# A change to a kernel

A Trainium2 kernel in Tile. Each change is traced through the code before it is run; then its result is given, and at the end why.

## The inputs

From the reference program:

~~~python
D_MODEL = 1024
BATCH = 1
SEQ = 256
DEPTH = 1
HEAD_DIM = 64
MOBA_HEADS = D_MODEL // 128
MOBA_WIDTH = MOBA_HEADS * HEAD_DIM
DIFF_HEADS = D_MODEL // 256
DIFF_QK_WIDTH = DIFF_HEADS * 2 * HEAD_DIM
DIFF_VDIM = 2 * HEAD_DIM
DIFF_WIDTH = DIFF_HEADS * DIFF_VDIM
MIX_WIDTH = MOBA_WIDTH + DIFF_WIDTH
IN_WIDTH = 4 * MOBA_WIDTH + 2 * DIFF_QK_WIDTH + 2 * DIFF_WIDTH
MOBA_BLOCK = 256
MOBA_TOPK = 3
MOBA_QCHUNK = 32
DIFF_QBLOCK = 128
NORM_EPS = 1e-6
NEG_INF = -1e30
kernel_name = "hymba_moba_diffattn_alibi_block"
_drawn_inputs = setup_inputs
def setup_inputs(seed: int = 0) -> dict:
    key = jax.random.key(seed)
    ks = jax.random.split(key, 13)
    f32 = jnp.float32
    nrm = lambda k, shape: jax.random.normal(k, shape, dtype=f32)
    return {
        "x": nrm(ks[0], (BATCH, SEQ, D_MODEL)),
        "norm_g": 1.0 + 0.02 * nrm(ks[1], (DEPTH, D_MODEL)),
        "w_in": nrm(ks[2], (DEPTH, D_MODEL, IN_WIDTH)) * D_MODEL ** -0.5,
        "moba_q_norm": 1.0 + 0.02 * nrm(ks[3], (DEPTH, HEAD_DIM)),
        "moba_k_norm": 1.0 + 0.02 * nrm(ks[4], (DEPTH, HEAD_DIM)),
        "diff_q_norm": 1.0 + 0.02 * nrm(ks[5], (DEPTH, HEAD_DIM)),
        "diff_k_norm": 1.0 + 0.02 * nrm(ks[6], (DEPTH, HEAD_DIM)),
        "lambda_q1": 0.1 * nrm(ks[7], (DEPTH, HEAD_DIM)),
        "lambda_k1": 0.1 * nrm(ks[8], (DEPTH, HEAD_DIM)),
        "lambda_q2": 0.1 * nrm(ks[9], (DEPTH, HEAD_DIM)),
        "lambda_k2": 0.1 * nrm(ks[10], (DEPTH, HEAD_DIM)),
        "diff_subln": 1.0 + 0.02 * nrm(ks[11], (DEPTH, DIFF_VDIM)),
        "w_out": nrm(ks[12], (DEPTH, MIX_WIDTH, D_MODEL)) * MIX_WIDTH ** -0.5,
    }
def setup_inputs(seed=0):
    import zlib
    import numpy as np
    out = dict(_drawn_inputs(seed))
    spreads = {}
    factors = {'norm_g': 4.009,
     'moba_q_norm': 8.0,
     'moba_k_norm': 8.0,
     'diff_q_norm': 8.0,
     'diff_k_norm': 8.0,
     'lambda_q1': 25.992,
     'lambda_k1': 40.624,
     'lambda_q2': 21.78,
     'lambda_k2': 32.977,
     'diff_subln': 24.467}
    for name, (base, spread) in spreads.items():
        noise = np.random.default_rng([zlib.crc32(name.encode()), seed]).standard_normal(out[name].shape)
        drawn = base * np.exp(spread * noise) if base else spread * noise
        out[name] = __import__('jax').numpy.asarray(drawn.astype(out[name].dtype))
    for name, factor in factors.items():
        out[name] = (out[name] * factor).astype(out[name].dtype)
    return out
~~~

## The kernel

This version passes the check below. Lines that stand in the diff are not repeated here, as marked.

~~~python
from contextlib import ExitStack
import concourse.bass as bass
import concourse.tile as tile
from concourse import mybir
from concourse.masks import make_identity
from concourse._compat import with_exitstack
F32 = mybir.dt.float32
F32R = mybir.dt.float32r
I32 = mybir.dt.int32
AF = mybir.ActivationFunctionType
ALU = mybir.AluOpType
AX = mybir.AxisListType
P = 128
S = 256
D = 1024
KT = D // P
EPS = 1e-6
NEG = -1e34
FLT_MAX = 3.4e38
# ... lines 20 to 25 stand in the diff
    tc: tile.TileContext,
    x: bass.AP,
    xw: bass.AP,
    w: bass.AP,
    small: bass.AP,
    lam: bass.AP,
    out: bass.AP,
):
    nc = tc.nc
    const = ctx.enter_context(tc.tile_pool(name="const", bufs=1))
    raw_pool = ctx.enter_context(tc.tile_pool(name="raw", bufs=3))
# ... lines 37 to 58 stand in the diff
    ident = const.tile([P, P], F32, name="ident")
    make_identity(nc, ident)
    dist = const.tile([P, S], F32, name="dist")
    nc.gpsimd.iota(dist, pattern=[[1, S]], base=-P, channel_multiplier=-1,
                   allow_small_or_imprecise_dtypes=True)
    nc.gpsimd.affine_select(out=dist, in_=dist, pattern=[[-1, S]], compare_op=ALU.is_ge,
                            fill=NEG, base=P, channel_multiplier=1)
    bias = []
    for h in range(8):
        b = const.tile([P, S], F32, name=f"bias{h}")
        nc.gpsimd.tensor_scalar(out=b, in0=dist, scalar1=2.0 ** -(h + 1), scalar2=None, op0=ALU.mult)
        bias.append(b)
    kbd = [const.tile([P, 4, 2, S], F32R, name=f"kbd{i}") for i in range(2)]
    for t in kbd:
        nc.gpsimd.memset(t[0:64, :, 1, :].bitcast(F32), 0.0)
        nc.gpsimd.memset(t[64:128, :, 0, :].bitcast(F32), 0.0)
    xhi = const.tile([P, KT, S], F32R, name="xhi")
    xlo = const.tile([P, KT, S], F32R, name="xlo")
    def split_x(kt):
        src = first[kt][:, 0:S]
# ... lines 79 to 89 stand in the diff
        nc.vector.tensor_tensor(out=a, in0=a, in1=y, op=ALU.mult)
        nc.vector.scalar_tensor_tensor(out=y, in0=a, scalar=N2, in1=y, op0=ALU.add, op1=ALU.mult)
        nc.vector.scalar_tensor_tensor(out=a, in0=m, scalar=-0.5, in1=y, op0=ALU.mult, op1=ALU.mult)
        nc.vector.tensor_tensor(out=a, in0=a, in1=y, op=ALU.mult)
        if c is not None:
            nc.vector.tensor_tensor(out=y, in0=y, in1=c, op=ALU.mult)
# ... lines 96 to 411 stand in the diff
    x = np.ascontiguousarray(f["x"][0])
    w_in, w_out = f["w_in"][0], f["w_out"][0]
# ... lines 414 to 424 stand in the diff
    arrays = {"x": x, "xw": xw, "w": np.concatenate(pieces, 0), "small": small, "lam": np.tile(lam, (P, 1))}
    return {k: np.ascontiguousarray(v) for k, v in arrays.items()}
def kernel(**inputs):
    import concourse.bacc as _bacc
    import concourse.tile as _tile
    from concourse.bass_utils import run_bass_kernel_spmd as _run
    arrays = _layout(inputs)
    nc = _bacc.Bacc("TRN2", target_bir_lowering=False, num_devices=1)
    args = [nc.dram_tensor(n, a.shape, mybir.dt.from_np(a.dtype), kind="ExternalInput").ap()
            for n, a in arrays.items()]
    args.append(nc.dram_tensor("out", (S, D), F32, kind="ExternalOutput").ap())
    with _tile.TileContext(nc) as tc:
        kernel_body(tc, *args)
    r = _run(nc, [arrays], core_ids=[0])
    return r.results[0]["out"].reshape(1, S, D)
~~~

## The check

Each version is built for the chip and then run in the instruction-level simulator with its race detector on. The run must end, and the outputs must be finite and agree with the reference within bounds. A version can fail by a data race, a semaphore race, a deadlock, NaN or inf, wrong values, a read of memory that it has not written, or a refusal by the build. The simulator fills memory that was never written with NaN and refuses most reads of bytes that still belong to an earlier tile. Tile gives a tile its slot at its first write; tiles of one tag take their slots in the order in which the code first writes them, while other ready work may be reordered; a deadlock over slots is found when the kernel is built.

## Change 1, to the kernel above

~~~diff
--- before.py
+++ after.py
@@ -20,6 +20,23 @@
 MAGIC = float(0x5F1FFFF9)
 N1, N2 = 0.703952253, 0.703952253 * 2.38924456
 LAMBDA_INIT = 0.2
+LOAD_AHEAD, SPLIT_AHEAD = 16, 8
+CHUNKS = ["mg", "dq", "dk", "mq", "mk", "dv", "mv", "dg"]
+GAIN = {"mq": 8, "mk": 9, "dq": 10, "dk": 11, "subln": 12}
+PASSES = ((0, 0), (0, 1), (1, 0))
+MAPS = ((0, 0, S), (1, S, S), (0, 2 * S, P), (1, 2 * S + P, P))
+PLAN = {
+    16: ["post dq"], 21: ["T dq"],
+    24: ["post dk"], 29: ["T dk"], 30: ["rb"],
+    32: ["post mq"], 33: ["S d0"], 36: ["S d1"], 38: ["T mq"],
+    39: ["S d2"],
+    40: ["post mk"], 42: ["S d3"],
+    46: ["T mk"],
+    48: ["post dv"], 49: ["AT d0"], 50: ["AV d0", "S m0"], 51: ["AT d1"], 52: ["AV d1", "norm d"],
+    53: ["S m1"], 55: ["AT m0"],
+    56: ["post mv", "S m2"], 58: ["AV m0", "AT m1", "T d"], 59: ["S m3"], 60: ["AV m1"], 62: ["AT m2"], 63: ["AV m2"],
+    65: ["AT m3"], 66: ["AV m3", "mix m"], 70: ["T m"],
+}
 @with_exitstack
 def kernel_body(
     ctx: ExitStack,
@@ -37,22 +54,22 @@
     wsp = ctx.enter_context(tc.tile_pool(name="wsp", bufs=6))
     work = ctx.enter_context(tc.tile_pool(name="work", bufs=2))
     stat = ctx.enter_context(tc.tile_pool(name="stat", bufs=3))
-    ps_proj = ctx.enter_context(tc.tile_pool(name="ps_proj", bufs=4, space=bass.MemoryType.PSUM))
-    ps_att = ctx.enter_context(tc.tile_pool(name="ps_att", bufs=2, space=bass.MemoryType.PSUM))
+    psum = ctx.enter_context(tc.tile_pool(name="psum", bufs=8, space=bass.MemoryType.PSUM))
+    ctx.enter_context(tc.manual_schedule(engines={mybir.EngineType.PE}))
+    def bank(name):
+        return psum.tile([P, 512], F32, tag="ps", name=name)
+    def tile768(name):
+        return work.tile([P, 768], F32, tag="p768", bufs=8, name=name)
     sm = const.tile([P, 16], F32, name="sm")
     first = []
     for kt in range(KT):
-        t = work.tile([P, 768], F32, tag="p768", bufs=8, name="first")
+        t = tile768("first")
         nc.sync.dma_start(out=t, in_=xw[kt])
         first.append(t)
         if kt == 0:
             nc.sync.dma_start(out=sm, in_=small)
     xn = const.tile([P, 2, D], F32, name="xn")
-    for t in range(2):
-        nc.sync.dma_start(out=xn[:, t], in_=x[t * P:(t + 1) * P])
     lv = const.tile([P, 2, 2, 64], F32, name="lv")
-    PIECE = {"dq": (0, 1), "dk": (2, 3), "mq": (4, 5), "mk": (6, 7), "dv": (8, 9), "mv": (10, 11),
-             "dg": (12, 13), "o0m": (14,), "o0d": (15,), "o1m": (16,), "o1d": (17,)}
     warm = const.tile([P, 2], F32, name="warm")
     nc.vector.memset(warm, 0.0)
     nc.scalar.activation(out=warm, in_=warm, func=AF.Sigmoid)
@@ -79,11 +96,10 @@
         nc.scalar.activation(out=xhi[:, kt], in_=src, func=AF.Copy, scale=sm[:, kt:kt + 1])
         nc.vector.scalar_tensor_tensor(out=xlo[:, kt], in0=src, scalar=sm[:, kt:kt + 1],
                                        in1=xhi[:, kt].bitcast(F32), op0=ALU.mult, op1=ALU.subtract)
-    def rsqrt_scaled(m, n, c=None):
+    def rsqrt_scaled(m, n, c, f):
         y = stat.tile([P, n], F32, tag="ny", name="ny")
         a = stat.tile([P, n], F32, tag="na", name="na")
         q = stat.tile([P, n], F32, tag="nq", name="nq")
-        f = stat.tile([P, n], F32, tag="nf", name="nf")
         nc.vector.tensor_scalar(out=y.bitcast(I32), in0=m.bitcast(I32), scalar1=-0.5, scalar2=MAGIC,
                                 op0=ALU.mult, op1=ALU.add)
         nc.vector.scalar_tensor_tensor(out=a, in0=m, scalar=-N1, in1=y, op0=ALU.mult, op1=ALU.mult)
@@ -96,316 +112,331 @@
         nc.vector.tensor_scalar(out=q, in0=a, scalar1=1.5, scalar2=2.5, op0=ALU.mult, op1=ALU.add)
         nc.vector.tensor_tensor(out=q, in0=q, in1=a, op=ALU.mult)
         nc.vector.scalar_tensor_tensor(out=f, in0=q, scalar=1.875, in1=y, op0=ALU.add, op1=ALU.mult)
-        return f
     r = const.tile([P, 2], F32, name="r")
     r2 = const.tile([P, 2], F32, name="r2")
+    rk = const.tile([P, 2, 8], F32, name="rk")
     rq = const.tile([P, 2, 8], F32, name="rq")
-    rk = const.tile([P, 2, 8], F32, name="rk")
     rb = const.tile([P, S], F32, name="rb")
     def row_stats():
         ssx = const.tile([P, 4], F32, name="ssx")
         for t in range(2):
             for c in range(2):
-                junk = work.tile([P, 512], F32, tag="tmp", bufs=4, name="junk")
+                junk = tile768("junk")[:, 0:512]
                 nc.scalar.activation(out=junk, in_=xn[:, t, c * 512:(c + 1) * 512], func=AF.Square,
                                      accum_out=ssx[:, 2 * t + c:2 * t + c + 1])
         m = const.tile([P, 2], F32, name="mx")
         nc.vector.tensor_reduce(out=m, in_=ssx.rearrange("p (t c) -> p t c", c=2), axis=AX.X, op=ALU.add)
         nc.vector.tensor_scalar(out=m, in0=m, scalar1=1.0 / D, scalar2=EPS, op0=ALU.mult, op1=ALU.add)
-        nc.vector.tensor_copy(out=r, in_=rsqrt_scaled(m, 2))
+        rsqrt_scaled(m, 2, None, r)
         nc.vector.scalar_tensor_tensor(out=r2, in0=r, scalar=1.0 / 64, in1=r, op0=ALU.mult, op1=ALU.mult)
-        ps = ps_proj.tile([P, 512], F32, tag="proj", name="rb_ps")
-        for t in range(2):
-            nc.tensor.transpose(ps[:, t * P:(t + 1) * P], r[:, t:t + 1].to_broadcast([P, P]), ident)
-        nc.scalar.activation(out=rb, in_=ps[:, 0:S], func=AF.Copy)
         rbc = r.unsqueeze(2).to_broadcast([P, 2, 8])
         nc.vector.tensor_copy(out=rk, in_=rbc)
         nc.vector.tensor_scalar(out=rq, in0=rbc, scalar1=0.125, scalar2=None, op0=ALU.mult)
-    raws = {}
-    def load_w(name):
-        for i, pc in enumerate(PIECE[name]):
-            t = raw_pool.tile([P, 2048], F32, tag="raw", name=f"w_{name}{i}")
-            nc.sync.dma_start(out=t, in_=w[pc])
-            raws[name, i] = t
-    def split_w(src, half):
-        sl = src[:, half * 1024:(half + 1) * 1024]
+    def row_bcast():
+        ps = bank("rb_ps")
+        for t in range(2):
+            nc.tensor.transpose(ps[:, t * P:(t + 1) * P], r[:, t:t + 1].to_broadcast([P, P]), ident)
+        nc.scalar.activation(out=rb, in_=ps[:, 0:S], func=AF.Copy)
+    nlam = const.tile([P, 1], F32, name="nlam")
+    def lambdas():
+        nc.sync.dma_start(out=lv.rearrange("p a b d -> p (a b d)"), in_=lam)
+        lsum = const.tile([P, 2], F32, name="lsum")
+        lprod = const.tile([P, 2, 64], F32, name="lprod")
+        nc.vector.tensor_tensor(out=lprod, in0=lv[:, :, 0, :], in1=lv[:, :, 1, :], op=ALU.mult)
+        nc.vector.tensor_reduce(out=lsum, in_=lprod, axis=AX.X, op=ALU.add)
+        lexp = const.tile([P, 2], F32, name="lexp")
+        nc.scalar.activation(out=lexp, in_=lsum, func=AF.Exp)
+        nc.vector.scalar_tensor_tensor(out=nlam, in0=lexp[:, 1:2], scalar=LAMBDA_INIT, in1=lexp[:, 0:1],
+                                       op0=ALU.subtract, op1=ALU.subtract)
+    raws, pieces = {}, {}
+    def load_w(i):
+        t = raw_pool.tile([P, 2048], F32, tag="raw", name=f"w{i}")
+        nc.sync.dma_start(out=t, in_=w[i])
+        raws[i] = t
+    def split_w(i):
         hi = wsp.tile([P, 1024], F32R, tag="whi", name="whi")
         lo = wsp.tile([P, 1024], F32R, tag="wlo", name="wlo")
-        nc.scalar.activation(out=hi, in_=sl, func=AF.Copy)
-        nc.vector.tensor_tensor(out=lo, in0=sl, in1=hi.bitcast(F32), op=ALU.subtract)
-        return hi, lo
-    def proj_nat(name):
-        load_w(name)
-        acc = [ps_proj.tile([P, 512], F32, tag="proj", name=f"acc_{name}{t}") for t in range(2)]
-        for i in range(2):
-            for half in range(2):
-                hi, lo = split_w(raws[name, i], half)
-                for j in range(2):
-                    kt = i * 4 + half * 2 + j
-                    c = slice(j * 512, (j + 1) * 512)
-                    for t in range(2):
-                        ts = slice(t * P, (t + 1) * P)
-                        nc.tensor.matmul(acc[t], lhsT=xhi[:, kt, ts], rhs=hi[:, c], start=kt == 0, stop=False)
-                        nc.tensor.matmul(acc[t], lhsT=xhi[:, kt, ts], rhs=lo[:, c], start=False, stop=False)
-                        nc.tensor.matmul(acc[t], lhsT=xlo[:, kt, ts], rhs=hi[:, c], start=False,
-                                         stop=kt == KT - 1)
-        return acc
-    def proj_first():
-        big = [ps_att.tile([P, 1024], F32, tag="att", name=f"acc_first{t}") for t in range(2)]
-        acc = [big[m // 2][:, (m % 2) * 512:(m % 2) * 512 + S] for m in range(4)]
-        for i in range(KT // 2):
-            hi = wsp.tile([P, 1024], F32R, tag="whi", name="whi")
-            lo = wsp.tile([P, 1024], F32R, tag="wlo", name="wlo")
+        if i < 4:
             for j in range(2):
-                kt = 2 * i + j
-                split_x(kt)
-                src, o = first[kt][:, S:768], j * 512
-                nc.scalar.activation(out=hi[:, o:o + 512], in_=src, func=AF.Copy)
-                nc.vector.tensor_tensor(out=lo[:, o:o + 512], in0=src, in1=hi[:, o:o + 512].bitcast(F32),
-                                        op=ALU.subtract)
-                for m in range(4):
-                    c = slice(o + m * P, o + (m + 1) * P)
-                    nc.tensor.matmul(acc[m], lhsT=hi[:, c], rhs=xhi[:, kt], start=kt == 0, stop=False)
-                    nc.tensor.matmul(acc[m], lhsT=hi[:, c], rhs=xlo[:, kt], start=False, stop=False)
-                    nc.tensor.matmul(acc[m], lhsT=lo[:, c], rhs=xhi[:, kt], start=False, stop=kt == KT - 1)
-        return acc
-    def proj_T_m(name, m):
-        if m == 0:
-            load_w(name)
-        hi, lo = split_w(raws[name, m // 2], m % 2)
-        acc = ps_proj.tile([P, 512], F32, tag="proj", name=f"acc_{name}{m}")
-        for kt in range(KT):
+                src, o = first[2 * i + j][:, S:768], slice(j * 512, (j + 1) * 512)
+                split_x(2 * i + j)
+                nc.scalar.activation(out=hi[:, o], in_=src, func=AF.Copy)
+                nc.vector.tensor_tensor(out=lo[:, o], in0=src, in1=hi[:, o].bitcast(F32), op=ALU.subtract)
+        else:
+            h = (i % 2) * 1024
+            sl = raws[(i - 4) // 2][:, h:h + 1024]
+            nc.scalar.activation(out=hi, in_=sl, func=AF.Copy)
+            nc.vector.tensor_tensor(out=lo, in0=sl, in1=hi.bitcast(F32), op=ALU.subtract)
+        pieces[i] = (hi, lo)
+    acc = {}
+    def unit_nat(name, kt, piece):
+        if kt == 0:
+            acc[name] = [bank(f"acc_{name}{t}") for t in range(2)]
+        wp = pieces[piece]
+        c = slice((kt % 2) * 512, (kt % 2) * 512 + 512)
+        for t in range(2):
+            ts = slice(t * P, (t + 1) * P)
+            for i, (a, b) in enumerate(PASSES):
+                nc.tensor.matmul(acc[name][t], lhsT=(xhi, xlo)[a][:, kt, ts], rhs=wp[b][:, c],
+                                 start=kt == 0 and i == 0, stop=kt == KT - 1 and i == 2)
+    def unit_T(name, u, piece):
+        m, half = u // 2, u % 2
+        if half == 0:
+            acc[name, m] = bank(f"acc_{name}{m}")
+        wp = pieces[piece]
+        for kt in range(half * 4, half * 4 + 4):
             c = slice(kt * P, (kt + 1) * P)
-            nc.tensor.matmul(acc[:, 0:S], lhsT=hi[:, c], rhs=xhi[:, kt], start=kt == 0, stop=False)
-            nc.tensor.matmul(acc[:, 0:S], lhsT=hi[:, c], rhs=xlo[:, kt], start=False, stop=False)
-            nc.tensor.matmul(acc[:, 0:S], lhsT=lo[:, c], rhs=xhi[:, kt], start=False, stop=kt == KT - 1)
-        return acc[:, 0:S]
-    def qk_post(acc, gain, is_q):
+            for i, (a, b) in enumerate(PASSES):
+                nc.tensor.matmul(acc[name, m][:, 0:S], lhsT=wp[a][:, c], rhs=(xhi, xlo)[b][:, kt],
+                                 start=kt == 0 and i == 0, stop=kt == KT - 1 and i == 2)
+    def T_banks(nat):
+        res = []
+        for t in range(2):
+            ps = bank("T_ps")
+            for b in range(4):
+                nc.tensor.transpose(ps[:, b * P:(b + 1) * P], nat[t][:, b * P:(b + 1) * P], ident)
+            res.append(ps)
+        return res
+    nat, qk = {}, {}
+    def post_qk(name):
         ss = stat.tile([P, 2, 8], F32, tag="ss", name="ss")
+        m = stat.tile([P, 16], F32, tag="m", name="m")
         for t in range(2):
             sq = work.tile([P, 512], F32, tag="tmp", bufs=4, name="sq")
-            nc.scalar.activation(out=sq, in_=acc[t], func=AF.Square)
+            nc.scalar.activation(out=sq, in_=acc[name][t], func=AF.Square)
             nc.vector.tensor_reduce(out=ss[:, t], in_=sq.rearrange("p (h d) -> p h d", d=64), axis=AX.X,
                                     op=ALU.add)
-        m = stat.tile([P, 16], F32, tag="m", name="m")
-        for t in range(2):
             nc.vector.tensor_scalar(out=m[:, 8 * t:8 * t + 8], in0=ss[:, t], scalar1=r2[:, t:t + 1], scalar2=EPS,
                                     op0=ALU.mult, op1=ALU.add)
-        f = rsqrt_scaled(m, 16, (rq if is_q else rk).rearrange("p t h -> p (t h)"))
-        f = f.rearrange("p (t h) -> p t h", t=2)
-        ps = ps_att.tile([P, 1024], F32, tag="att", name="qkT_ps")
+        f = stat.tile([P, 16], F32, tag="f", name="f")
+        rsqrt_scaled(m, 16, (rq if name[1] == "q" else rk).rearrange("p t h -> p (t h)"), f)
+        nat[name] = []
         for t in range(2):
             qn = work.tile([P, 512], F32, tag="tmp", bufs=4, name="qn")
             nc.vector.tensor_tensor(out=qn.rearrange("p (h d) -> p h d", d=64),
-                                    in0=acc[t].rearrange("p (h d) -> p h d", d=64),
-                                    in1=f[:, t].unsqueeze(2).to_broadcast([P, 8, 64]), op=ALU.mult)
-            for pr in range(4):
-                nc.tensor.transpose(ps[:, pr * S + t * P:pr * S + (t + 1) * P], qn[:, pr * P:(pr + 1) * P], ident)
-        if is_q:
-            hi = work.tile([P, 4, S], F32R, tag="thi", name="qhi")
-            lo = work.tile([P, 4, S], F32R, tag="tlo", name="qlo")
-            nc.scalar.activation(out=hi.rearrange("p a b -> p (a b)"), in_=ps, func=AF.Copy, scale=gain)
-            nc.vector.scalar_tensor_tensor(out=lo.rearrange("p a b -> p (a b)"), in0=ps, scalar=gain,
-                                           in1=hi.rearrange("p a b -> p (a b)").bitcast(F32),
-                                           op0=ALU.mult, op1=ALU.subtract)
-            return hi, lo
-        for c in range(2):
-            rows = slice(c * 64, (c + 1) * 64)
-            src = ps[rows].rearrange("p (a b) -> p a b", a=4)
-            nc.scalar.activation(out=kbd[0][rows, :, c, :], in_=src, func=AF.Copy, scale=gain[rows])
-            nc.vector.scalar_tensor_tensor(out=kbd[1][rows, :, c, :], in0=src, scalar=gain[rows],
-                                           in1=kbd[0][rows, :, c, :].bitcast(F32),
-                                           op0=ALU.mult, op1=ALU.subtract)
-        return kbd
-    def v_post(acc):
-        hi = work.tile([P, 2, 512], F32R, tag="vhi", bufs=1, name="vhi")
-        lo = work.tile([P, 2, 512], F32R, tag="vlo", bufs=1, name="vlo")
-        for t in range(2):
-            nc.scalar.activation(out=hi[:, t], in_=acc[t], func=AF.Copy, scale=r[:, t:t + 1])
-            nc.vector.scalar_tensor_tensor(out=lo[:, t], in0=acc[t], scalar=r[:, t:t + 1],
-                                           in1=hi[:, t].bitcast(F32), op0=ALU.mult, op1=ALU.subtract)
-        return hi, lo
-    MAPS = [(0, 0, S), (1, S, S), (0, 2 * S, P), (1, 2 * S + P, P)]
-    def softmax_pair(pr, q, k, biases):
-        qhi, qlo = q
-        khi, klo = k
-        ps = ps_att.tile([P, 1024], F32, tag="att", name="s_ps")
-        for o, n, qs, ks in ((0, 512, slice(P, 2 * P), slice(0, S)), (512, 256, slice(0, P), slice(0, P))):
-            ops = ((qhi, khi), (qhi, klo), (qlo, khi))
-            for i, (a, b) in enumerate(ops):
-                nc.tensor.matmul(ps[:, o:o + n], lhsT=a[:, pr, qs], rhs=b[:, pr, :, ks],
+                                    in0=acc[name][t].rearrange("p (h d) -> p h d", d=64),
+                                    in1=f[:, 8 * t:8 * t + 8].unsqueeze(2).to_broadcast([P, 8, 64]), op=ALU.mult)
+            nat[name].append(qn)
+    def T_qk(name):
+        gain = sm[:, GAIN[name]:GAIN[name] + 1]
+        banks = T_banks(nat[name])
+        if name[1] == "q":
+            qk[name] = [work.tile([P, 4, S], F32R, tag=t, name=name) for t in ("thi", "tlo")]
+            rows = [(slice(0, P), [t for t in qk[name]])]
+        else:
+            qk[name] = kbd
+            rows = [(slice(c * 64, c * 64 + 64), [t[:, :, c] for t in kbd]) for c in range(2)]
+        for t in range(2):
+            ts = slice(t * P, (t + 1) * P)
+            for rs, (hi, lo) in rows:
+                src = banks[t][rs].rearrange("p (a b) -> p a b", a=4)
+                nc.scalar.activation(out=hi[rs, :, ts], in_=src, func=AF.Copy, scale=gain[rs])
+                nc.vector.scalar_tensor_tensor(out=lo[rs, :, ts], in0=src, scalar=gain[rs],
+                                               in1=hi[rs, :, ts].bitcast(F32), op0=ALU.mult, op1=ALU.subtract)
+    vv = {}
+    def post_v(name):
+        vv[name] = work.tile([P, 2, 512], F32, tag="v", name=name)
+        for t in range(2):
+            nc.scalar.activation(out=vv[name][:, t], in_=acc[name][t], func=AF.Copy, scale=r[:, t:t + 1])
+    probs, sums = {}, {}
+    def scores(g, pr):
+        qt, biases = ("dq", (bias[2 * pr + 1],) * 2) if g == "d" else ("mq", (bias[2 * pr], bias[2 * pr + 1]))
+        ps = [bank("s1_ps"), bank("s0_ps")]
+        for o, n, qs, ks in ((0, 512, slice(P, S), slice(0, S)), (1, 256, slice(0, P), slice(0, P))):
+            for i, (a, b) in enumerate(PASSES):
+                nc.tensor.matmul(ps[o][:, 0:n], lhsT=qk[qt][a][:, pr, qs], rhs=kbd[b][:, pr, :, ks],
                                  start=i == 0, stop=i == 2)
-        p = work.tile([P, 768], F32, tag="p768", bufs=8, name="p")
+        p = tile768("p")
         mx = stat.tile([P, 4], F32, tag="mx", name="nmax")
-        sm_ = stat.tile([P, 4], F32, tag="sums", name="sums")
+        sums[g, pr] = stat.tile([P, 4], F32, tag="sums", bufs=6, name="sums")
         for i, (c, o, n) in enumerate(MAPS):
-            nc.vector.tensor_tensor_reduce(out=p[:, o:o + n], in0=ps[:, o:o + n], in1=biases[c][:, S - n:],
-                                           scale=-1.0, scalar=3.0e38, op0=ALU.add, op1=ALU.min,
-                                           accum_out=mx[:, i:i + 1])
+            nc.vector.tensor_tensor_reduce(out=p[:, o:o + n], in0=ps[o // 512][:, o % 512:o % 512 + n],
+                                           in1=biases[c][:, S - n:], scale=-1.0, scalar=3.0e38,
+                                           op0=ALU.add, op1=ALU.min, accum_out=mx[:, i:i + 1])
         for i, (c, o, n) in enumerate(MAPS):
             nc.scalar.activation(out=p[:, o:o + n], in_=p[:, o:o + n], func=AF.Exp, scale=-1.0,
-                                 bias=mx[:, i:i + 1], accum_out=sm_[:, i:i + 1])
+                                 bias=mx[:, i:i + 1], accum_out=sums[g, pr][:, i:i + 1])
+        if g == "m":
+            for t in range(2):
+                nc.vector.reciprocal(out=mrs[:, t, 2 * pr:2 * pr + 2], in_=sums[g, pr][:, 2 - 2 * t:4 - 2 * t])
+            probs[g, pr] = [(p[:, h * S:(h + 1) * S], p[:, 512 + h * P:512 + (h + 1) * P]) for h in range(2)]
+            return
         rs = stat.tile([P, 4], F32, tag="rs", name="rs")
-        nc.vector.reciprocal(out=rs, in_=sm_)
-        return p, rs
-    def probs_T(heads):
-        ps = ps_att.tile([P, 1024], F32, tag="att", name="aT_ps")
-        for h, (a1, a0) in enumerate(heads):
-            nc.tensor.transpose(ps[:, h * S:h * S + P], a0, ident)
-            nc.tensor.transpose(ps[:, h * S + P:(h + 1) * S], a1[:, 0:P], ident)
-            nc.tensor.transpose(ps[:, 512 + h * P:512 + (h + 1) * P], a1[:, P:S], ident)
-        hi = work.tile([P, 768], F32R, tag="athi", name="athi")
-        lo = work.tile([P, 768], F32R, tag="atlo", name="atlo")
-        nc.scalar.activation(out=hi, in_=ps[:, 0:768], func=AF.Copy)
-        nc.vector.tensor_tensor(out=lo, in0=ps[:, 0:768], in1=hi.bitcast(F32), op=ALU.subtract)
-        return hi, lo
-    PASSES = ((0, 0), (0, 1), (1, 0))
-    mg_acc = proj_first()
-    row_stats()
-    gT = const.tile([P, 4, S], F32, name="gT")
-    for m in range(4):
-        nc.vector.tensor_tensor(out=gT[:, m], in0=mg_acc[m], in1=rb, op=ALU.mult)
-    for c in range(2):
-        sg = work.tile([P, 512], F32, tag="tmp", bufs=4, name="sg")
-        gv = gT.rearrange("p a b -> p (a b)")[:, c * 512:(c + 1) * 512]
-        nc.scalar.activation(out=sg, in_=gv, func=AF.Sigmoid)
-        nc.gpsimd.tensor_tensor(out=gv, in0=gv, in1=sg, op=ALU.mult)
-    nc.sync.dma_start(out=lv.rearrange("p a b d -> p (a b d)"), in_=lam)
-    lsum = const.tile([P, 2], F32, name="lsum")
-    lprod = const.tile([P, 2, 64], F32, name="lprod")
-    nc.vector.tensor_tensor(out=lprod, in0=lv[:, :, 0, :], in1=lv[:, :, 1, :], op=ALU.mult)
-    nc.vector.tensor_reduce(out=lsum, in_=lprod, axis=AX.X, op=ALU.add)
-    lexp = const.tile([P, 2], F32, name="lexp")
-    nc.scalar.activation(out=lexp, in_=lsum, func=AF.Exp)
-    nlam = const.tile([P, 1], F32, name="nlam")
-    nc.vector.scalar_tensor_tensor(out=nlam, in0=lexp[:, 1:2], scalar=LAMBDA_INIT, in1=lexp[:, 0:1],
-                                   op0=ALU.subtract, op1=ALU.subtract)
-    dq = qk_post(proj_nat("dq"), sm[:, 10:11], True)
-    dk = qk_post(proj_nat("dk"), sm[:, 11:12], False)
-    dA = []
-    for h in range(4):
-        if h % 2 == 0:
-            apair = work.tile([P, 768], F32, tag="p768", bufs=8, name="A")
-        sl = bias[2 * h + 1]
-        p, rs = softmax_pair(h, dq, dk, (sl, sl))
-        nr = stat.tile([P, 2], F32, tag="nr", name="nr")
-        nc.vector.tensor_tensor(out=nr, in0=rs.rearrange("p (a b) -> p a b", b=2)[:, :, 1],
-                                in1=nlam.to_broadcast([P, 2]), op=ALU.mult)
-        o = (h % 2) * 384
+        nc.vector.reciprocal(out=rs, in_=sums[g, pr])
+        rs2 = rs.rearrange("p (a b) -> p a b", b=2)
+        cf = stat.tile([P, 2], F32, tag="cf", name="cf")
+        nc.vector.scalar_tensor_tensor(out=cf, in0=rs2[:, :, 1], scalar=nlam,
+                                       in1=sums[g, pr].rearrange("p (a b) -> p a b", b=2)[:, :, 0],
+                                       op0=ALU.mult, op1=ALU.mult)
+        for t in range(2):
+            nc.vector.tensor_copy(out=drs[:, t, pr:pr + 1], in_=rs[:, 2 - 2 * t:3 - 2 * t])
+        if pr % 2 == 0:
+            probs[g, pr // 2] = []
+            probs["A"] = tile768("A")
+        o = (pr % 2) * 384
+        seg = []
         for i, (off, n) in enumerate(((0, S), (2 * S, P))):
-            nc.vector.tensor_scalar(out=p[:, off + n:off + 2 * n], in0=p[:, off + n:off + 2 * n],
-                                    scalar1=nr[:, i:i + 1], scalar2=None, op0=ALU.mult)
-            nc.vector.scalar_tensor_tensor(out=apair[:, o:o + n], in0=p[:, off:off + n],
-                                           scalar=rs[:, 2 * i:2 * i + 1], in1=p[:, off + n:off + 2 * n],
-                                           op0=ALU.mult, op1=ALU.add)
+            a = probs["A"][:, o:o + n]
+            nc.vector.scalar_tensor_tensor(out=a, in0=p[:, off + n:off + 2 * n], scalar=cf[:, i:i + 1],
+                                           in1=p[:, off:off + n], op0=ALU.mult, op1=ALU.add)
+            seg.append(a)
             o += n
-        dA.append((apair[:, (h % 2) * 384:(h % 2) * 384 + S], apair[:, (h % 2) * 384 + S:(h % 2) * 384 + 384]))
-    dv = v_post(proj_nat("dv"))
-    d_ps = None
-    for hp in range(2):
-        at = probs_T(dA[2 * hp:2 * hp + 2])
-        if d_ps is None:
-            d_ps = ps_att.tile([P, 1024], F32, tag="att", name="d_ps")
-        for hh in range(2):
-            h = 2 * hp + hh
-            c = slice(h * P, (h + 1) * P)
-            for t in range(2):
-                o = d_ps[:, t * 512 + h * P:t * 512 + (h + 1) * P]
-                blocks = [(0, hh * S + t * P)] + ([(1, 512 + hh * P)] if t else [])
-                for bi, (kt, off) in enumerate(blocks):
-                    for i, (ai, vi) in enumerate(PASSES):
-                        nc.tensor.matmul(o, lhsT=at[ai][:, off:off + P], rhs=dv[vi][:, kt, c],
-                                         start=bi == 0 and i == 0, stop=bi == len(blocks) - 1 and i == 2)
-    dss = stat.tile([P, 8], F32, tag="dss", name="dss")
-    for t in range(2):
-        sq = work.tile([P, 512], F32, tag="tmp", bufs=4, name="dsq")
-        nc.scalar.activation(out=sq, in_=d_ps[:, t * 512:(t + 1) * 512], func=AF.Square)
-        nc.vector.tensor_reduce(out=dss[:, 4 * t:4 * t + 4], in_=sq.rearrange("p (h d) -> p h d", d=P),
-                                axis=AX.X, op=ALU.add)
-    dm = stat.tile([P, 8], F32, tag="dm", name="dm")
-    nc.vector.tensor_scalar(out=dm, in0=dss, scalar1=1.0 / P, scalar2=EPS, op0=ALU.mult, op1=ALU.add)
-    dmc = stat.tile([P, 8], F32, tag="dmc", name="dmc")
-    nc.vector.tensor_scalar(out=dmc, in0=dm, scalar1=FLT_MAX, scalar2=None, op0=ALU.min)
-    fin = stat.tile([P, 8], F32, tag="fin", name="fin")
-    nc.vector.tensor_scalar(out=fin, in0=dm, scalar1=FLT_MAX, scalar2=1.0 - LAMBDA_INIT, op0=ALU.is_le,
-                            op1=ALU.mult)
-    df = rsqrt_scaled(dmc, 8, fin)
+        probs[g, pr // 2].append(tuple(seg))
+    pT = {}
+    def probs_T(g, hp):
+        ps = [bank("aT_ps"), bank("aT_ps")]
+        for h, (a1, a0) in enumerate(probs[g, hp]):
+            nc.tensor.transpose(ps[0][:, h * S:h * S + P], a0, ident)
+            nc.tensor.transpose(ps[0][:, h * S + P:(h + 1) * S], a1[:, 0:P], ident)
+            nc.tensor.transpose(ps[1][:, h * P:(h + 1) * P], a1[:, P:S], ident)
+        t = work.tile([P, 768], F32, tag="pT", bufs=3, name="pT")
+        nc.scalar.activation(out=t[:, 0:512], in_=ps[0], func=AF.Copy)
+        nc.vector.tensor_copy(out=t[:, 512:768], in_=ps[1][:, 0:256])
+        pT[g, hp] = t
+    o_ps = {}
+    def attend(g, hp):
+        if hp == 0:
+            o_ps[g] = [bank(f"{g}o_ps") for _ in range(2)]
+        n, v, at = (P, vv["dv"], pT[g, hp]) if g == "d" else (64, vv["mv"], pT[g, hp])
+        for t in range(2):
+            for hh in range(2):
+                c = slice((2 * hp + hh) * n, (2 * hp + hh + 1) * n)
+                nc.tensor.matmul(o_ps[g][t][:, c], lhsT=at[:, hh * S + t * P:hh * S + (t + 1) * P],
+                                 rhs=v[:, 0, c], start=True, stop=t == 0)
+                if t:
+                    nc.tensor.matmul(o_ps[g][t][:, c], lhsT=at[:, 512 + hh * P:512 + (hh + 1) * P],
+                                     rhs=v[:, 1, c], start=False, stop=True)
+    drs = const.tile([P, 2, 4], F32, name="drs")
+    mrs = const.tile([P, 2, 8], F32, name="mrs")
     dT = const.tile([P, 4, S], F32, name="dT")
-    dT_ps = ps_att.tile([P, 1024], F32, tag="att", name="dT_ps")
-    for t in range(2):
-        dn = work.tile([P, 512], F32, tag="tmp", bufs=4, name="dn")
-        nc.vector.tensor_tensor(out=dn.rearrange("p (h d) -> p h d", d=P),
-                                in0=d_ps[:, t * 512:(t + 1) * 512].rearrange("p (h d) -> p h d", d=P),
-                                in1=df[:, 4 * t:4 * t + 4].unsqueeze(2).to_broadcast([P, 4, P]), op=ALU.mult)
-        for h in range(4):
-            nc.tensor.transpose(dT_ps[:, h * S + t * P:h * S + (t + 1) * P], dn[:, h * P:(h + 1) * P], ident)
-    nc.scalar.activation(out=dT.rearrange("p a b -> p (a b)"), in_=dT_ps, func=AF.Copy, scale=sm[:, 12:13])
-    mq = qk_post(proj_nat("mq"), sm[:, 8:9], True)
-    mk = qk_post(proj_nat("mk"), sm[:, 9:10], False)
-    mP = []
-    for pr in range(4):
-        p, rs = softmax_pair(pr, mq, mk, (bias[2 * pr], bias[2 * pr + 1]))
-        for i, (c, o, n) in enumerate(MAPS):
-            nc.vector.tensor_scalar(out=p[:, o:o + n], in0=p[:, o:o + n], scalar1=rs[:, i:i + 1], scalar2=None,
-                                    op0=ALU.mult)
-        mP.append([(p[:, 0:S], p[:, 512:640]), (p[:, S:2 * S], p[:, 640:768])])
-    mv = v_post(proj_nat("mv"))
+    def norm_d():
+        ss = stat.tile([P, 2, 4], F32, tag="dss", name="dss")
+        for t in range(2):
+            sq = tile768("dsq")[:, 0:512]
+            nc.scalar.activation(out=sq, in_=o_ps["d"][t], func=AF.Square)
+            nc.vector.tensor_reduce(out=ss[:, t], in_=sq.rearrange("p (h d) -> p h d", d=P), axis=AX.X, op=ALU.add)
+        ssf, drf = ss.rearrange("p t h -> p (t h)"), drs.rearrange("p t h -> p (t h)")
+        m = stat.tile([P, 8], F32, tag="dm", name="dm")
+        mc = stat.tile([P, 8], F32, tag="dmc", name="dmc")
+        fin = stat.tile([P, 8], F32, tag="fin", name="fin")
+        f = stat.tile([P, 8], F32, tag="df", name="df")
+        nc.vector.tensor_tensor(out=m, in0=ssf, in1=drf, op=ALU.mult)
+        nc.vector.tensor_tensor(out=m, in0=m, in1=drf, op=ALU.mult)
+        nc.vector.tensor_scalar(out=m, in0=m, scalar1=1.0 / P, scalar2=EPS, op0=ALU.mult, op1=ALU.add)
+        nc.vector.tensor_scalar(out=mc, in0=m, scalar1=FLT_MAX, scalar2=None, op0=ALU.min)
+        nc.vector.tensor_scalar(out=fin, in0=m, scalar1=FLT_MAX, scalar2=1.0 - LAMBDA_INIT, op0=ALU.is_le,
+                                op1=ALU.mult)
+        nc.vector.tensor_tensor(out=fin, in0=fin, in1=drf, op=ALU.mult)
+        rsqrt_scaled(mc, 8, fin, f)
+        nat["d"] = []
+        for t in range(2):
+            dn = tile768("dn")[:, 0:512]
+            nc.vector.tensor_tensor(out=dn.rearrange("p (h d) -> p h d", d=P),
+                                    in0=o_ps["d"][t].rearrange("p (h d) -> p h d", d=P),
+                                    in1=f[:, 4 * t:4 * t + 4].unsqueeze(2).to_broadcast([P, 4, P]), op=ALU.mult)
+            nat["d"].append(dn)
+    def T_d():
+        for t, ps in enumerate(T_banks(nat["d"])):
+            nc.scalar.activation(out=dT[:, :, t * P:(t + 1) * P], in_=ps.rearrange("p (a b) -> p a b", a=4),
+                                 func=AF.Copy, scale=sm[:, GAIN["subln"]:GAIN["subln"] + 1])
+    gm = const.tile([P, 2, 512], F32, name="gm")
+    def gate_m():
+        for t in range(2):
+            sg = tile768("sg")[:, 0:512]
+            nc.scalar.activation(out=sg, in_=acc["mg"][t], func=AF.Sigmoid, scale=r[:, t:t + 1])
+            nc.vector.scalar_tensor_tensor(out=gm[:, t], in0=acc["mg"][t], scalar=r[:, t:t + 1], in1=sg,
+                                           op0=ALU.mult, op1=ALU.mult)
     mix = {}
-    mix["m"] = [work.tile([P, 4, S], F32R, tag=t, name="mixm") for t in ("thi", "tlo")]
-    for pr in range(4):
-        at = probs_T(mP[pr])
-        o_ps = ps_att.tile([P, 1024], F32, tag="att", name="o_ps")
-        o0 = o_ps[:, 0:512]
-        o1 = o0.rearrange("p (h q) -> p h q", h=2)[:, :, P:S]
-        c = slice(pr * P, (pr + 1) * P)
-        for i, (ai, vi) in enumerate(PASSES):
-            nc.tensor.matmul(o0, lhsT=mv[vi][:, 0, c], rhs=at[ai][:, 0:512], start=i == 0, stop=False)
-        for i, (ai, vi) in enumerate(PASSES):
-            nc.tensor.matmul(o1, lhsT=mv[vi][:, 1, c], rhs=at[ai][:, 512:768], start=False, stop=i == 2)
-        mm = work.tile([P, S], F32, tag="mm", bufs=4, name="mm")
-        for c in range(2):
-            rows = slice(c * 64, (c + 1) * 64)
-            nc.vector.tensor_tensor(out=mm[rows], in0=o_ps[rows, c * S:(c + 1) * S], in1=gT[rows, pr],
-                                    op=ALU.mult)
-        nc.scalar.activation(out=mix["m"][0][:, pr], in_=mm, func=AF.Copy)
-        nc.gpsimd.tensor_tensor(out=mix["m"][1][:, pr], in0=mm, in1=mix["m"][0][:, pr].bitcast(F32),
-                                op=ALU.subtract)
-    mix["d"] = [work.tile([P, 4, S], F32R, tag=t, name="mixd") for t in ("thi", "tlo")]
-    for h in range(4):
-        acc = proj_T_m("dg", h)
+    def mix_tiles(g):
+        mix[g] = [work.tile([P, 4, S], F32R, tag=t, name="mix" + g) for t in ("thi", "tlo")]
+    def mix_m():
+        nat["m"] = []
+        for t in range(2):
+            nc.gpsimd.tensor_tensor(out=gm[:, t].rearrange("p (h d) -> p h d", d=64),
+                                    in0=gm[:, t].rearrange("p (h d) -> p h d", d=64),
+                                    in1=mrs[:, t].unsqueeze(2).to_broadcast([P, 8, 64]), op=ALU.mult)
+            mn = tile768("mn")[:, 0:512]
+            nc.vector.tensor_tensor(out=mn, in0=o_ps["m"][t], in1=gm[:, t], op=ALU.mult)
+            nat["m"].append(mn)
+    def T_m():
+        mix_tiles("m")
+        for t, ps in enumerate(T_banks(nat["m"])):
+            ts = slice(t * P, (t + 1) * P)
+            src = ps.rearrange("p (a b) -> p a b", a=4)
+            hi, lo = mix["m"]
+            nc.scalar.activation(out=hi[:, :, ts], in_=src, func=AF.Copy)
+            nc.vector.tensor_tensor(out=lo[:, :, ts], in0=src, in1=hi[:, :, ts].bitcast(F32), op=ALU.subtract)
+    def gate_d(h):
+        if h == 0:
+            mix_tiles("d")
+        a = acc["dg", h][:, 0:S]
+        hi, lo = [t[:, h] for t in mix["d"]]
         z = work.tile([P, S], F32, tag="mm", bufs=4, name="z")
-        nc.vector.tensor_tensor(out=z, in0=acc, in1=rb, op=ALU.mult)
         sg = work.tile([P, S], F32, tag="mm", bufs=4, name="sgd")
+        nc.vector.tensor_tensor(out=z, in0=a, in1=rb, op=ALU.mult)
         nc.scalar.activation(out=sg, in_=z, func=AF.Sigmoid)
         nc.vector.tensor_tensor(out=z, in0=z, in1=dT[:, h], op=ALU.mult)
         nc.vector.tensor_tensor(out=z, in0=z, in1=sg, op=ALU.mult)
-        nc.scalar.activation(out=mix["d"][0][:, h], in_=z, func=AF.Copy)
-        nc.vector.tensor_tensor(out=mix["d"][1][:, h], in0=z, in1=mix["d"][0][:, h].bitcast(F32),
-                                op=ALU.subtract)
-    oacc = {(c, t): ps_proj.tile([P, 512], F32, tag="proj", name=f"oacc{c}{t}") for c in range(2) for t in range(2)}
-    order = [("m", 0), ("m", 1), ("d", 0), ("d", 1)]
-    for gi, (grp, c) in enumerate(order):
-        name = f"o{c}{grp}"
-        load_w(name)
-        for half in range(2):
-            hi, lo = split_w(raws[name, 0], half)
-            for j in range(2):
-                kt = half * 2 + j
-                cs = slice(j * 512, (j + 1) * 512)
-                first = gi < 2 and kt == 0
-                last = gi >= 2 and kt == 3
+        nc.scalar.activation(out=hi, in_=z, func=AF.Copy)
+        nc.gpsimd.tensor_tensor(out=lo, in0=z, in1=hi.bitcast(F32), op=ALU.subtract)
+    def unit_out(u, piece):
+        gi, kt = u // 4, u % 4
+        g, c = "ddmm"[gi], gi % 2
+        if gi < 2 and kt == 0:
+            acc["o", c] = [bank(f"oacc{c}{t}") for t in range(2)]
+        wp = pieces[piece]
+        cs = slice((kt % 2) * 512, (kt % 2) * 512 + 512)
+        for t in range(2):
+            ts = slice(t * P, (t + 1) * P)
+            for i, (a, b) in enumerate(PASSES):
+                nc.tensor.matmul(acc["o", c][t], lhsT=mix[g][a][:, kt, ts], rhs=wp[b][:, cs],
+                                 start=gi < 2 and kt == 0 and i == 0, stop=gi >= 2 and kt == 3 and i == 2)
+        if gi >= 2 and kt == 3:
+            for t in range(2):
+                o = tile768("o")[:, 0:512]
+                cs = slice(c * 512, (c + 1) * 512)
+                nc.vector.tensor_tensor(out=o, in0=acc["o", c][t], in1=xn[:, t, cs], op=ALU.add)
+                nc.sync.dma_start(out=out[t * P:(t + 1) * P, cs], in_=o)
+    def task(what):
+        kind, _, arg = what.partition(" ")
+        if kind == "post":
+            (post_v if arg[1] == "v" else post_qk)(arg)
+        elif kind == "T":
+            {"d": T_d, "m": T_m}.get(arg, lambda: T_qk(arg))()
+        elif kind == "S":
+            scores(arg[0], int(arg[1]))
+        elif kind == "AT":
+            probs_T(arg[0], int(arg[1]))
+        elif kind == "AV":
+            attend(arg[0], int(arg[1]))
+        else:
+            {"rb": row_bcast, "norm": norm_d, "mix": mix_m}[kind]()
+    NU = 8 * 8 + 16
+    done_l = done_s = 0
+    for u in range(NU):
+        while done_l < 18 and 8 + 4 * done_l <= u + LOAD_AHEAD:
+            load_w(done_l)
+            done_l += 1
+            if done_l == 1:
                 for t in range(2):
-                    ts = slice(t * P, (t + 1) * P)
-                    a = oacc[c, t]
-                    nc.tensor.matmul(a, lhsT=mix[grp][0][:, kt, ts], rhs=hi[:, cs], start=first, stop=False)
-                    nc.tensor.matmul(a, lhsT=mix[grp][0][:, kt, ts], rhs=lo[:, cs], start=False, stop=False)
-                    nc.tensor.matmul(a, lhsT=mix[grp][1][:, kt, ts], rhs=hi[:, cs], start=False, stop=last)
-        if gi >= 2:
-            for t in range(2):
-                o = work.tile([P, 512], F32, tag="tmp", bufs=4, name="o")
-                cs = slice(c * 512, (c + 1) * 512)
-                nc.vector.tensor_tensor(out=o, in0=oacc[c, t], in1=xn[:, t, cs], op=ALU.add)
-                nc.sync.dma_start(out=out[t * P:(t + 1) * P, cs], in_=o)
+                    nc.sync.dma_start(out=xn[:, t], in_=x[t * P:(t + 1) * P])
+        while done_s < NU // 2 and 2 * done_s <= u + SPLIT_AHEAD:
+            split_w(done_s)
+            done_s += 1
+        if u == 8:
+            row_stats()
+            gate_m()
+            lambdas()
+        for what in PLAN.get(u, ()):
+            task(what)
+        if u < 56:
+            unit_nat(CHUNKS[u // 8], u % 8, u // 2)
+        elif u < 64:
+            unit_T("dg", u - 56, u // 2)
+            if u % 2:
+                gate_d((u - 56) // 2)
+        else:
+            unit_out(u - 64, u // 2)
 def _layout(inputs):
     import numpy as np
     f = {k: np.asarray(v) for k, v in inputs.items()}
@@ -414,11 +445,12 @@
     col = {n: w_in[:, i * 512:(i + 1) * 512]
            for i, n in enumerate(["mq", "mk", "mv", "mg", "dq", "dk", "dv", "dg"])}
     xw = np.concatenate([x.T.reshape(KT, P, S), col["mg"].reshape(KT, P, 512)], 2)
-    pieces = [col[n].reshape(2, 4, P, 512).transpose(0, 2, 1, 3).reshape(2, P, 2048)
-              for n in ["dq", "dk", "mq", "mk", "dv", "mv"]]
+    pieces = [col[n].reshape(2, 4, P, 512).transpose(0, 2, 1, 3).reshape(2, P, 2048) for n in CHUNKS[1:-1]]
     pieces.append(col["dg"].reshape(KT, P, 2, 2, P).transpose(2, 1, 3, 0, 4).reshape(2, P, 2048))
-    pieces += [w_out[:, j * 512:(j + 1) * 512].reshape(2, 4, P, 512).transpose(0, 2, 1, 3).reshape(2, P, 2048)
-               for j in range(2)]
+    for half in (1, 0):
+        for j in range(2):
+            c = w_out[half * 512:(half + 1) * 512, j * 512:(j + 1) * 512]
+            pieces.append(c.reshape(4, P, 512).transpose(1, 0, 2).reshape(1, P, 2048))
     gain = [np.tile(f[n][0], 2) for n in ("moba_q_norm", "moba_k_norm", "diff_q_norm", "diff_k_norm")]
     small = np.concatenate([f["norm_g"][0].reshape(KT, P).T, np.stack(gain + [f["diff_subln"][0]] * 4, 1)], 1)
     lam = np.concatenate([f[n][0] for n in ("lambda_q1", "lambda_k1", "lambda_q2", "lambda_k2")])
~~~

### Trace

**Step 1. The diff, hunk by hunk.**
- H1 adds `LOAD_AHEAD`, `SPLIT_AHEAD`, `CHUNKS`, `GAIN`, `PASSES`, `MAPS` and the unit-to-task table `PLAN`.
- H2 replaces two PSUM pools by one, tag `ps`, 8 slots of [P,512]. It puts PE under a manual schedule, adds `tile768`, and moves the `xn` loads.
- H3 makes `rsqrt_scaled` write into a given `f`.
- H4 rewrites the body: `row_stats`, `row_bcast`, `lambdas`, `load_w`, `split_w`, the units, `post_qk`, `T_qk`, `scores`, `probs_T`, `attend`, `norm_d`, `T_d`, the gates, the mixes and the driver loop. New tiles are `gm`, `drs`, `mrs`, and tags `v`, `pT`, `f`, `cf`, `df`.
- H5 reorders the weight pieces in `_layout`.

**Step 2. Loads and raw slots (3).** `8 + 4 * done_l <= u + 16` loads raws 0, 1, 2 at u=0 and raw n at u=4n-8. `2 * done_s <= u + 8` splits pieces 0..4 at u=0. Piece 4 reads `raws[0]`, loaded just above. Raw n-3 has its last split at u=4n-10, ahead of load n. The last raw, 17, feeds pieces 38 and 39, and `NU // 2` is 40. The counts agree.

**Step 3. Split slots (6).** At u=2k piece k+4 is split and pieces k..k+4 are live, which is five. The slot comes from piece k-2, whose matmuls are already traced. No cycle arises here.

**Step 4. Does the layout match?** Pieces 4..7 are dq, raws 0 and 1; u=8 is kt 0 and u=15 is kt 7 in piece 7. For dg, u=56 and u=57 use piece 28, which is raw 12 half 0, m=0, with kt 0..3 and then 4..7. For the output, raw 14 is `half` 1, j=0, matching `"ddmm"[0]`, c=0; raw 16 is half 0 for u=72. All agree.

**Step 5. PSUM slots, 8, with PE in written order.** u=0 takes two for mg, and `gate_m` at u=8 reads them. At u=50 the lasting ones are mv acc (2) and `o_ps["d"]` (2), which leaves four for `aT_ps` and the score banks, drained by ACT and DVE from earlier work only. At u=58 `o_ps["m"]` (2), dg (1), `aT_ps` (2) and `T_ps` (2) total seven. From u=68 four oacc banks stand beside `o_ps["m"]`, freed by `mix_m`, and then two for `T m`. No PE instruction needs a bank whose reader depends on later PE work.

**Step 6. Do several start flags in one bank spoil `attend`?** For t=1 the pair `start=True` then `start=False` is adjacent on identical columns. The Trainium skill says a first matmul clears bits, not data, over the bank, so finished columns keep their values. A group is never interrupted, so this closes.

**Step 7. SBUF tags.** `tmp` (4) holds sq, sq, qn, qn per post, and each T (21, 29, 38, 46) comes before the next post (24, 32, 40). `thi`/`tlo` (2) go dq, mq, mixd at u=57 (dq last read by S d3 at 42), mixm at u=70 (mq last read at 59). `p768` (8) holds at most A tiles, three or four p tiles and two dn. `pT` (3) is read within a few units of its write. No slot cycle is visible.

**Step 8. Space.** Bytes per partition: const about 61,900; raw 24,576; wsp 49,152; work 24,576+8,192+16,384+8,192+9,216+4,096 = 70,656; stat about 1,900. The total is about 208,200, below the limit of about 212,800, and 32-byte padding of the small tiles adds a few hundred. It fits.

**Step 9. Arithmetic of the deferred normalisation.** `cf` = rs1·nlam·sum0 and A = p0 + cf·p1, which is the true A times sum0. `drs` takes rs[2] for t=0 and rs[0] for t=1, matching MAPS, where the first two entries are query block 1. `norm_d` multiplies by drs twice for the square and once in `fin`. The moba side has `mrs` from sums 2:4 for t=0. Both are right. Squares of unnormalised values could overflow slightly earlier, but only in a narrow window of lambda.

**Step 10. Operands.** The gpsimd operations use `gm`, `mrs`, `z`, `hi`, all SBUF. `attend` has fp32 on both sides. DVE operations take one PSUM input each. These are legal.

**Step 11. Who writes before each first read, over PLAN?**
- S d0 at 33 reads `qk["dq"]` (21) and kbd (29). T mk at 46 overwrites kbd after S d3 at 42, and S m0 at 50 follows.
- AT d0 at 49 follows S d1 at 36. AV d0 at 50 follows post dv at 48. `norm d` at 52 follows AV d1 in the same list.
- AV m0 at 58 follows post mv at 56 and AT m0 at 55. AT m3 at 65 follows S m3 at 59. T m at 70 precedes the first m unit at 72.
- `rb` is written at 30 and read first by `gate_d` at 57.

**Step 12. And `dT`?** `gate_d` reads it: `nc.vector.tensor_tensor(out=z, in0=z, in1=dT[:, h], op=ALU.mult)`. Its only writer is `T_d`: `nc.scalar.activation(out=dT[:, :, t * P:(t + 1) * P], ...)`. By hand:
- u=56: tasks `post mv`, `S m2`; then `unit_T("dg", 0, 28)`; u is even, so no gate.
- u=57: no PLAN entry; `unit_T("dg", 1, 28)`; `if u % 2` holds, so `gate_d(0)` is traced and reads `dT[:, 0]`, 256 columns on 128 partitions.
- u=58: `PLAN[58]` holds `"T d"`, the first write of `dT`.

Could something earlier fill `dT`? It is only `const.tile([P, 4, S], F32, name="dT")`; no memset follows, and `T d` appears in no other entry.

Could the scheduler move the write ahead? Dependences follow the traced order, so the later write is a write-after-read on `gate_d(0)` and must follow it. The manual PE order also puts these transposes after the dg unit. The read therefore meets bytes without a writer on every schedule. `gate_d(1)` at u=59 and later gates do see the write; only head 0 is hit.

**Step 13. Weighing.** Slots, banks, layout and arithmetic hold. The one certain fault is the read of `dT[:, 0]` at u=57, one unit before its first write at u=58. It should show as a read of memory that no instruction has written, as unwritten bytes in the simulator. The NaN that would spread to the output is the consequence, ranked after the read itself.

Verdict before the run: it reads memory that it has not written, or goes out of bounds (chance of passing: 3 in 100).

### Result

The version read memory that it had not written, or went out of bounds.

~~~text
RuntimeError: Attempt to read data for sbuf tensor dT_140 (id: 40) accessed memory that's uninitialized
~~~

## Trying a fix

Step 12 found this fault: `dT_140` (id: 40) is its `dT`, and the uninitialized read is `gate_d(0)` at u=57. The repair must trace `T_d` between `norm d` at 52 and that gate; a `PLAN` entry at 57 does so.

~~~diff
--- before.py
+++ after.py
@@ -35,5 +35,5 @@
     48: ["post dv"], 49: ["AT d0"], 50: ["AV d0", "S m0"], 51: ["AT d1"], 52: ["AV d1", "norm d"],
     53: ["S m1"], 55: ["AT m0"],
-    56: ["post mv", "S m2"], 58: ["AV m0", "AT m1", "T d"], 59: ["S m3"], 60: ["AV m1"], 62: ["AT m2"], 63: ["AV m2"],
+    56: ["post mv", "S m2"], 57: ["T d"], 58: ["AV m0", "AT m1"], 59: ["S m3"], 60: ["AV m1"], 62: ["AT m2"], 63: ["AV m2"],
     65: ["AT m3"], 66: ["AV m3", "mix m"], 70: ["T m"],
 }
~~~

Tasks of a unit precede its gate, so both halves of `dT` are written before `gate_d(0)`. The two `T_ps` banks now come before `AV m0`; they need only `dn` from u=52, and ACT drains them without later PE work. No tile or byte is added. What remains is a second fault that the first hid, such as overflow in the deferred normalisation of step 9. Chance of passing: 88 in 100.

The patched version passed the check.

The run confirms that with `57: ["T d"]` every check holds, so no second fault that the check reports lay behind the first; the patched version was not run on a chip. The patch cures the fault, since `dT` is now written before its first read. It gives up only the place of `unit_T("dg", 1, 28)`, `AV m0` and `AT m1` ahead of `T d` on PE. By the code, the end of the list at 56 would also put the write before the gate; that place was not run.

## Why change 1 failed

The deciding rule is that a DVE read of an SBUF tile, such as `gate_d`'s of `dT`, needs an earlier traced write of those bytes; it comes from the code and the message. Before the change the order of the body protected these lines: the activation into `dT` stood ahead of the loop that called `proj_T_m("dg", h)` and read `dT[:, h]`.

A chip would be harmed too (not run): nothing in the code fills those bytes first, so the gate of head 0 of the differential branch would be multiplied by leftover SBUF contents in place of that head's output.

The trace in hindsight. The verdict before the run was right, by the right cause. Step 12 decided it. Recounted and matching: from raw 2 on, raw n loads at u=4n-8, the `work` pool is 70,656 bytes per partition, and all SBUF comes to about 208,200 against about 212,800. Step 12's claim that only head 0 is hit also holds, since `gate_d(1)` runs at u=59. The patched version, which differs from the failing one only in the place of `"T d"`, settles the doubts on slots, banks, the piece order and the rescaled normalisation of steps 2 to 9, as far as the check goes. Step 9's remark on earlier overflow stays an estimate that no run tests closely. Step 7's "at most" for `p768` is false as written: the eight `first` tiles fill all eight slots at the start, and `junk`, `sg`, `dsq`, `mn` and `o` use the tag too.

To carry over. When a straight sequence becomes a table of tasks keyed by step, find for each part of a tile the entry that first writes it and the first step that reads it, including reads issued by the driver loop outside the table, and compare the two numbers together with the order inside one step.
